# A change to a kernel

A Trainium2 kernel in raw Bass. Each change is traced through the code before it is run; then its result is given, and at the end why.

## The inputs

From the reference program:

~~~python
D_MODEL = 1024
BATCH = 1
SEQ = 256
DEPTH = 2
GDN_HEADS = D_MODEL // 256
GDN_DK = 128
GDN_DV = 128
GDN_CONV = 4
GDN_CHUNK = 64
MOBA_HEADS = D_MODEL // 128
MOBA_DH = 64
MOBA_BLOCK = 256
MOBA_TOPK = 3
MOBA_QCHUNK = 32
ROPE_DIMS = MOBA_DH // 4
ROPE_THETA = 500000.0
GDN_QK_W = GDN_HEADS * GDN_DK
GDN_V_W = GDN_HEADS * GDN_DV
MOBA_W = MOBA_HEADS * MOBA_DH
D_MIX = GDN_V_W + MOBA_W
IN_SPLITS = (GDN_QK_W, GDN_QK_W, GDN_V_W, GDN_HEADS, GDN_HEADS, GDN_V_W, MOBA_W, MOBA_W, MOBA_W)
N_IN = sum(IN_SPLITS)
D_FF = 256 * ((8 * D_MODEL // 3 + 255) // 256)
FFN_CONV = 3
DEEPNORM_ALPHA = (2 * DEPTH) ** 0.25
DEEPNORM_BETA = (8 * DEPTH) ** -0.25
LN_EPS = 1e-5
NORM_EPS = 1e-6
GRID_W = 64
CTX_LEN = 256
N_MIXERS = 2
RET_HEADS = 4
RET_QK_DIM = D_MODEL // RET_HEADS
RET_V_DIM = 2 * D_MODEL // RET_HEADS
RET_CHUNK = 128
NAT_HEAD_DIM = 32
NAT_HEADS = D_MODEL // NAT_HEAD_DIM
NAT_WIN_ROWS = 8
NAT_WIN_COLS = 16
MLP_HIDDEN = 4 * D_MODEL
ROPE_BASE = 10000.0
def setup_inputs(seed=0):
    out = dict(first_inputs(seed))
    for name, value in second_inputs(seed + 1).items():
        if name != "x":
            out[name + "_2"] = value
    return out
def setup_inputs(seed=0):
    import zlib
    import numpy as np
    out = dict(_drawn_inputs(seed))
    spreads = {}
    factors = {'gdn_norm_g': 8.0, 'ffn_conv_b': 8.0, 'ada_b_2': 3.209, 'nat_rpb_2': 64.0}
    for name, (base, spread) in spreads.items():
        noise = np.random.default_rng([zlib.crc32(name.encode()), seed]).standard_normal(out[name].shape)
        drawn = base * np.exp(spread * noise) if base else spread * noise
        out[name] = jnp.asarray(drawn.astype(out[name].dtype))
    for name, factor in factors.items():
        out[name] = (out[name] * factor).astype(out[name].dtype)
    return out
~~~

## The kernel

This version passes the check below. Parts that the changes do not touch are left out, as marked.

~~~python
from contextlib import ExitStack, contextmanager
import concourse.bass as bass
from concourse import mybir
F32 = mybir.dt.float32
F32R = mybir.dt.float32r
ALU = mybir.AluOpType
ACT = mybir.ActivationFunctionType
AX_X = mybir.AxisListType.X
P = 128
D = 1024
KT = D // P
SEQ = 256
NT = SEQ // P
# ... lines 14 to 16 left out
HG, CHUNK = 4, 64
N_CHUNKS = SEQ // CHUNK
HM, DH = 8, 64
D_FF = 2816
FT = D_FF // P
COL_A, COL_Z, COL_QB = 1536, 1544, 2056
# ... lines 23 to 25 left out
GRID_W = 64
RAW_SLOTS, SPLIT_SLOTS, UNIT = 4, 2, 2048
# ... lines 28 to 35 left out
C_MISC = C_NAT + GRID_W
C_FOLD = C_MISC + 2
C_REV = C_FOLD + 24
C_SEL = C_REV + P
C_END = C_SEL + 39
# ... lines 41 to 128 left out
class Lane:
    def __init__(self, name, eng):
        self.name, self.eng = name, eng
        self.made, self.used, self.loop, self.unit = {}, {}, None, 0
    def _value(self, kind, counts, sem):
# ... lines 134 to 137 left out
        step = per.get(f"{kind} {sem}", 0)
        return counts[sem] + i * step if step else counts[sem]
    def gives(self, sem, by=1):
        self.made[sem] = self.made.get(sem, 0) + by
        return by
    def takes(self, sem, by=1):
        self.used[sem] = self.used.get(sem, 0) + by
        return self._value("used", self.used, sem)
    def beyond(self, sem, ahead):
        return self._value("used", self.used, sem) + ahead
# ... lines 148 to 150 left out
    def turns(self, key, n):
# ... lines 152 to 154 left out
        before = {f"{kind} {sem}": v for kind, counts in kinds for sem, v in counts.items()}
# ... lines 156 to 160 left out
        for kind, counts in kinds:
            for sem, v in counts.items():
                if v != before.get(f"{kind} {sem}", 0):
                    found[f"{kind} {sem}"] = v - before.get(f"{kind} {sem}", 0)
                    counts[sem] += (n - 1) * found[f"{kind} {sem}"]
        assert found == per, (key, found)
def build(nc, a, out):
    with ExitStack() as ctx:
        held = {}
        def on(name):
            if name not in held:
                held[name] = ctx.enter_context(nc.semaphore(name))
            return held[name]
        def tensors(scope):
            return lambda name, shape, dt=F32: scope.enter_context(nc.sbuf_tensor(name, [P] + shape, dt))
        sb = tensors(ctx)
        cst = sb("cst", [C_END])
        raw = sb("raw", [RAW_SLOTS, UNIT])
        w_hi = sb("w_hi", [SPLIT_SLOTS, UNIT], F32R)
        w_lo = sb("w_lo", [SPLIT_SLOTS, UNIT], F32R)
        xs = sb("xs", [NT, D])
        rows = sb("rows", [3, P])
        par = sb("par", [3, P])
        rows2 = sb("rows2", [2, P])
        par2 = sb("par2", [2, P])
# ... lines 186 to 191 stand in the diff
        cs = sb1("cs", [KT, 54])
        sb1("edge1", [8])
        xt_hi = sb1("xt_hi", [KT, SEQ], F32R)
        xt_lo = sb1("xt_lo", [KT, SEQ], F32R)
# ... lines 196 to 199 left out
        v_beta = sa("v_beta", [NT, 512])
        k_bg = sa("k_bg", [NT, 512])
        k_dec = sa("k_dec", [NT, 512])
        kn = sa("kn", [HG, SEQ])
        dec_y = sa("dec_y", [NT, 512])
        d_inc = sa("d_inc", [NT, 512])
        d_beta = sa("d_beta", [NT, 512])
        a_mat = sa("a_mat", [NT, 512])
        attn = sa("attn", [NT, 512])
        att2 = sa("att2", [2, NT, 512])
        x_inv = sa("x_inv", [NT, 512])
# ... lines 211 to 216 left out
        qk_t = sa("qk_t", [2 * HM // 2, SEQ])
        pm = sa("pm", [2, 384])
        pm_t = sa("pm_t", [2, 384])
        rot = pm_t[:, :, :].rearrange("p b c -> p (b c)")[:, 0:512].rearrange("p (i t h c) -> p i t h c", i=4, t=NT,
# ... lines 221 to 226 stand in the diff
        squares = att2[:, :, :, :].rearrange("p a t n -> p (a t n)").rearrange("p (f c) -> p f c", f=8)
        m_lev = [attn[:, :, 0:HG * CHUNK], attn[:, :, HG * CHUNK:2 * HG * CHUNK]]
        pa.close()
        pb = ExitStack()
        sbb = tensors(pb)
        h_hi = sbb("h_hi", [FT, SEQ], F32R)
        h_lo = sbb("h_lo", [FT, SEQ], F32R)
# ... lines 234 to 293 left out
        ps = [ctx.enter_context(nc.psum_tensor(f"ps{i}", [P, 512], F32)) for i in range(8)]
        V, A, G, T = nc.vector, nc.scalar, nc.gpsimd, nc.tensor
        ident = cst[:, C_ID:C_ID + P]
        ones = cst[:, C_ONE:C_ONE + P]
# ... lines 298 to 302 left out
            return ap.unsqueeze(1).to_broadcast([P, n, ap.shape[1]])
        def fetch(sp, halves):
            s = sp.unit % RAW_SLOTS
            sp.unit += 1
            sp.eng.wait_ge(on("w_split"), sp.takes("w_split"))
# ... lines 308 to 328 stand in the diff
            v = w.rearrange("(k p) n -> p k n", p=P)
            return [v[:, :, bass.ds(c, P)] for c in (c0, c1)]
        def rows_unit(w, k0, c0, n_k=4, width=512):
            v = w.rearrange("(k p) n -> p k n", p=P)
            h = n_k // 2
            return [v[:, bass.ds(k0 + h * j, h), bass.ds(c0, width)] for j in range(2)]
        def split_hi(act):
            s, t = act.unit % RAW_SLOTS, act.unit % SPLIT_SLOTS
            act.unit += 1
# ... lines 338 to 341 left out
            for h in range(2):
                w = slice(h * UNIT // 2, (h + 1) * UNIT // 2)
                nc.scalar.activation(w_hi[:, t, w], raw[:, s, w], ACT.Copy).then_inc(on("w_hi"), act.gives("w_hi"))
        def split_lo_half(dve, h):
            s, t = dve.unit % RAW_SLOTS, dve.unit % SPLIT_SLOTS
            dve.unit += h
# ... lines 348 to 350 left out
        def split_lo(dve):
            split_lo_half(dve, 0)
            split_lo_half(dve, 1).then_inc(on("w_split"), dve.gives("w_split"))
        def unit_slot(pe):
            t = pe.unit % SPLIT_SLOTS
            pe.unit += 1
            pe.eng.wait_ge(on("w_split"), pe.takes("w_split"))
# ... lines 358 to 366 left out
        def release(pe, bank=7):
            t = (pe.unit - 1) % SPLIT_SLOTS
            T.matmul(ps[bank][:, 508:510], w_hi[:, t, 0:P], w_hi[:, t, 0:2], start=True, stop=True).then_inc(
# ... lines 370 to 381 left out
        def up_unit_early(pe, outs, x_hi, x_lo, sem, behind_norm):
# ... lines 383 to 387 left out
            pe.eng.wait_ge(on("w_hi"), 2 * (both - RAW_SLOTS) - 1)
# ... lines 389 to 398 left out
            else:
                pe.eng.wait_ge(on("w_split"), both)
            for k in range(KT):
                T.matmul(outs[0], w_lo[:, t, k * P:(k + 1) * P], x_hi[:, k, :], start=False, stop=k == KT - 1)
            pe.eng.wait_ge(on("w_split"), both)
# ... lines 404 to 423 left out
        def out_held(pe):
            held = {}
            for t in range(NT):
                x = slice(t * P, (t + 1) * P)
                for c in range(2):
# ... lines 429 to 437 left out
                    last.then_inc(on("y_ps"), pe.gives("y_ps"))
        def down_by_tile(pe):
            pe.eng.wait_ge(on("h"), pe.takes("h", 2))
            hi, lo = unit_slot(pe)
            for t in range(NT):
# ... lines 443 to 450 left out
                last.then_inc(on("y_ps"), pe.gives("y_ps"))
        def down_held(pe):
            held = {}
            for t in range(NT):
                x = slice(t * P, (t + 1) * P)
                for n in range(2):
# ... lines 457 to 460 left out
                    for j in range(2):
                        f = FT - 4 + 2 * n + j
                        for c in range(2):
                            w = slice(j * D + c * 512, j * D + (c + 1) * 512)
                            first, last = three(ps[2 * c + t][:, :], h_hi[:, f, x], h_lo[:, f, x], hi[:, w], lo[:, w],
                                                False, n == j == 1)
                            if j == c == 0 and t == n:
                                begun(pe, first)
# ... lines 469 to 496 stand in the diff
        UNIT_BANK = (0, 4, 5)
        def mixer_steps():
            head = ["gram", ("mt", 0), "vt", ("mt", 1), "turn", ("mt", 2), ("mt", 3)]
            attention = {("y", 1): ("ma", 0), ("y", 2): ("mb", 0), ("x", 2): ("mc", 0),
                         ("y", 3): ("ma", 1), ("y", 4): ("mb", 1), ("x", 4): ("mc", 1),
                         ("y", 5): ("ma", 2), "uw": ("mb", 2), ("ws", 0): ("mc", 2),
                         ("ov", 0): ("ma", 3), ("ws", 1): ("mb", 3), ("ov", 1): ("mc", 3)}
            rule = [(part, n) for n in range(1, 6) for part in "yx"] + ["uw"]
            for n in range(N_CHUNKS):
                early = [[], [], ["oa"], ["oc"]][n]
                rule += [("ws", n)] + [(part, 0) for part in early] + [("ov", n)]
                if n == 2:
                    rule += [("ob", 0)]
            rule += [("out", 0), ("oa", 1), ("ob", 1), ("oc", 1), ("out", 1)]
            order = head
            for step in rule:
                order += [step] + ([attention[step]] if step in attention else [])
            return order
        def hs(h):
            return slice(h * P, (h + 1) * P)
# ... lines 517 to 520 left out
        def pe_start(pe):
            pe.eng.wait_ge(on("warm"), pe.takes("warm"))
            pe_warm(3)
            pe.eng.wait_ge(on("ident_in"), pe.takes("ident_in", 16))
            for t in range(NT):
                pe.eng.wait_ge(on(f"x_in{t}"), pe.takes(f"x_in{t}", 16))
                for k in range(KT):
                    ins = T.transpose(ps[2 * t + k // 4][:, hs(k % 4)], xs[:, t, k * P:(k + 1) * P], ident)
                ins.then_inc(on("xnt_ps"), pe.gives("xnt_ps"))
# ... lines 530 to 536 stand in the diff
                ins = T.transpose(ps[6][:, hs(n)], rows[:, n, :], ident)
            ins.then_inc(on("par_ps"), pe.gives("par_ps"))
        def pe_params2(pe):
            pe.eng.wait_ge(on("rows2_in"), pe.takes("rows2_in", 80))
            for n in range(2):
                ins = T.transpose(ps[7][:, hs(n)], rows2[:, n, :], ident)
            ins.then_inc(on("par2_ps"), pe.gives("par2_ps"))
        def pe_mixer(pe, l):
            for u in range(6):
# ... lines 546 to 554 left out
                if u == 0:
                    up_unit_early(pe, outs, xt_hi, xt_lo, "qkv_ps", l > 0)
                else:
                    up_unit(pe, outs, xt_hi, xt_lo, "qkv_ps")
                if u == 0:
# ... lines 560 to 565 stand in the diff
                if n == 1:
                    pe.eng.wait_ge(on("conv"), pe.takes("conv", 3))
# ... lines 568 to 573 stand in the diff
                        pe_step(pe, "kn")
                if n == 2:
                    pe.eng.wait_ge(on("tok_out"), pe.takes("tok_out", 4))
                if n < 3:
                    pe_step(pe, EARLY[n])
                if n == 2:
                    pe.eng.wait_ge(on("tok_out"), pe.takes("tok_out", 2))
# ... lines 581 to 594 stand in the diff
            pe.eng.wait_ge(on("mix_rule"), pe.takes("mix_rule", 2))
            out_held(pe)
            release(pe, 0)
        def pe_sums_end(pe):
            pe.eng.wait_ge(on("sums_row"), pe.takes("sums_row"))
            for t in range(NT):
                ins = T.matmul(ps[7][:, 320 + 16 * t:336 + 16 * t], sums_row[:, t * P:(t + 1) * P],
                               cst[:, C_FOLD:C_FOLD + 16], start=True, stop=True)
            ins.then_inc(on("ss_ps"), pe.gives("ss_ps"))
        def pe_step(pe, step):
            name, n = step if isinstance(step, tuple) else (step, 0)
            if name == "ss":
                pe.eng.wait_ge(on("lay_in"), pe.takes("lay_in", 64))
                pe.eng.wait_ge(on("sq"), pe.takes("sq", 4))
                for x in (xt_hi, xt_lo):
                    for k in range(KT):
                        T.matmul(ps[7][32 * (k % 4):32 * (k % 4) + 32, 64:64 + SEQ], ab[:, k, :], x[:, k, :].bitcast(F32),
                                 start=x is xt_hi and k < 4, stop=False)
                for f in range(8):
                    ins = T.matmul(ps[7][32 * (f % 4):32 * (f % 4) + 32, 64:64 + SEQ],
                                   cst[:, C_SEL + 7 - f:C_SEL + 39 - f], squares[:, f, :], start=False, stop=f >= 4)
                ins.then_inc(on("sums_ps"), pe.gives("sums_ps"))
            elif name == "gsum":
# ... lines 618 to 623 left out
                for t in range(NT):
                    T.matmul(ps[t][:, :], cst[:, C_BD:C_BD + P], dec_y[:, t, :], start=True, stop=True).then_inc(
# ... lines 626 to 646 left out
            elif name == "gram":
                for t in range(NT):
                    pe.eng.wait_ge(on("kn"), pe.takes("kn"))
# ... lines 650 to 656 left out
            elif name == "y":
                for t in range(NT):
                    pe.eng.wait_ge(on("x_inv"), pe.takes("x_inv"))
# ... lines 660 to 683 left out
            elif name == "uw":
                pe.eng.wait_ge(on("k_bg"), pe.takes("k_bg", 2))
# ... lines 686 to 700 left out
            elif name == "ws":
                t, half, other = n // 2, half_of(n % 2), half_of(1 - n % 2)
# ... lines 703 to 707 left out
                for h in range(HG):
                    ws = T.matmul(ps[4][other, hs(h)], w_t[:, h, tok], state[:, hs(h)], start=True, stop=True)
                    os_ = T.matmul(ps[t][half, hs(h)], qkv[:, h, tok], state[:, hs(h)], start=True, stop=True)
                ws.then_inc(on("ws_ps"), pe.gives("ws_ps"))
                os_.then_inc(on("os_ps"), pe.gives("os_ps"))
            elif name == "ov":
                t, lo = n // 2, CHUNK * (n % 2)
                half = slice(lo, lo + CHUNK)
# ... lines 716 to 769 left out
        def pe_norm(pe, src, bank=4, fold=False):
# ... lines 771 to 784 left out
        def pe_ffn(pe, l):
# ... lines 786 to 793 left out
            for j in range(FT // 2 - (2 if l + 1 < DEPTH else 1)):
# ... lines 795 to 809 left out
            else:
                down_by_tile(pe)
            if l + 1 == DEPTH:
                pe.eng.wait_ge(on("c_hi"), pe.takes("c_hi", NT))
            release(pe)
# ... lines 815 to 825 stand in the diff
            fetch_ada(sp, l, range(ADA_FIRST, ADA_UNITS))
            for c in range(2):
                after_ada(sp, l, c + 1)
                fetch(sp, rows_unit(w_out, 0, 512 * c))
# ... lines 830 to 832 left out
            with sp.turns("up", (FT - 2) // 4) as i:
# ... lines 834 to 836 left out
            for j in range(FT // 2):
                fetch(sp, rows_unit(w_down, 2 * j, 0, n_k=2, width=D))
        def pool_start(pool):
            G.memset(rows[:, :, :], 0.0).then_inc(on("p_step"), pool.gives("p_step"))
            G.memset(rows2[:, :, :], 0.0).then_inc(on("p_step"), pool.gives("p_step"))
            G.memset(cs[:, :, :], 0.0).then_inc(on("cs_zero"), pool.gives("cs_zero"))
# ... lines 843 to 857 left out
        def pool_params(pool, l):
# ... lines 859 to 863 left out
            def load(dst, src, sem="rows_in"):
                e.dma_start(dst, src).then_inc(on(sem), pool.gives(sem, 16))
# ... lines 866 to 885 left out
        def pool_mixer(pool, l):
# ... lines 887 to 889 left out
            for step in [*EARLY, *mixer_steps()]:
# ... lines 891 to 893 left out
                if name == "ss":
                    pool.eng.wait_ge(on("pow_in"), pool.takes("pow_in"))
                    G.tensor_tensor(gp[:, 64:80], gp[:, 64:80],
                                             cst[:, C_MISC:C_MISC + 1].to_broadcast([P, 16]), ALU.pow).then_inc(
                                                 on("pow_out"), pool.gives("pow_out"))
                elif name == "turn":
                    pool.eng.wait_ge(on("x_inv"), pool.takes("x_inv", NT))
# ... lines 901 to 903 left out
                    for t in range(NT):
# ... lines 905 to 907 left out
                        ins.then_inc(on("k_bg"), pool.gives("k_bg"))
# ... lines 909 to 912 left out
                elif name == "ob":
                    pool.eng.wait_ge(on("pow_in"), pool.takes("pow_in"))
                    at = 176 + 4 * n
                    G.tensor_tensor(gp[:, at:at + 4], gp[:, at:at + 4],
                                             cst[:, C_MISC:C_MISC + 1].to_broadcast([P, 4]), ALU.pow).then_inc(
# ... lines 918 to 922 left out
        def pool_norm(pool):
            for t in range(NT):
# ... lines 925 to 929 left out
                G.tensor_tensor(small[:, c:c + 1], small[:, c:c + 1],
                                         cst[:, C_MISC:C_MISC + 1], ALU.pow).then_inc(
                                             on("pow_out"), pool.gives("pow_out"))
        def act_copy(dst, src):
            return A.activation(dst, src, ACT.Copy)
        def act_start(act):
            act.started = 0
            act.used["w_used"] = 1
            for t in range(NT):
                act.eng.wait_ge(on("xnt_ps"), act.takes("xnt_ps"))
                for g in range(2):
                    act_copy(xt_hi[:, 4 * g:4 * g + 4, t * P:(t + 1) * P], heads(ps[2 * t + g][:, :], 4)).then_inc(
# ... lines 942 to 944 left out
        def act_params2(act):
            act.eng.wait_ge(on("par2_ps"), act.takes("par2_ps"))
            act_copy(par2[:, :, :], ps[7][:, 0:2 * P]).then_inc(on("par2"), act.gives("par2"))
            act.eng.wait_ge(on("par2"), act.given("par2"))
            act.eng.wait_ge(on("cs_zero"), act.takes("cs_zero"))
            A.activation(cs[:, :, 22:24], par2[:, 0, 64:80].rearrange("p (n k) -> p k n", n=2), ACT.Silu).then_inc(
                on("cs_in"), act.gives("cs_in"))
        def act_mixer(act, l):
            act.eng.wait_ge(on("par_ps"), act.takes("par_ps"))
            act_copy(par[:, :, :], ps[6][:, 0:3 * P]).then_inc(on("par"), act.gives("par"))
# ... lines 955 to 972 left out
            for n in range(4):
                if n < 3:
                    split_hi(act)
                else:
                    act_step(act, "kn")
                act.eng.wait_ge(on("proj_ps"), act.takes("proj_ps"))
                for t in range(NT):
                    src = ps[PROJ_BANK[n] + t][:, :]
                    if n == 0:
                        ins = A.activation(silu_z[:, t, :], src, ACT.Silu)
                    elif n == 3:
                        ins = act_copy(v_tok[:, t, :], src)
# ... lines 985 to 990 stand in the diff
            for step in mixer_steps():
                if step == ("x", 5):
                    split_hi(act)
                    split_hi(act)
                if step == ("out", 0):
                    act.eng.wait_ge(on("ada_used"), ADA_UNITS * (l + 1))
                    act_copy(ada_row, ps[5][:, :]).then_inc(on("ada_row"), act.gives("ada_row"))
                if step == ("out", 1):
                    split_hi(act)
                act_step(act, step)
            split_hi(act)
        def act_step(act, step):
            name, n = step if isinstance(step, tuple) else (step, 0)
            if name == "ss":
                act.eng.wait_ge(on("sums_ps"), act.takes("sums_ps"))
                act_copy(sums_row, ps[7][:, 64:64 + SEQ]).then_inc(on("sums_row"), act.gives("sums_row"))
# ... lines 1007 to 1030 left out
            elif name == "kn":
                for t in range(NT):
                    act.eng.wait_ge(on("rule_ps"), act.takes("rule_ps"))
                    act_copy(kn[:, :, t * P:(t + 1) * P], heads(ps[4 + 2 * t][:, :], HG)).then_inc(
                        on("kn"), act.gives("kn"))
            elif name == "y":
                for t in range(NT):
                    act.eng.wait_ge(on("yy_ps"), act.takes("yy_ps"))
                    act_copy(dec_y[:, t, 0:HG * CHUNK], ps[2 + t][:, 0:HG * CHUNK]).then_inc(on("yy"), act.gives("yy"))
            elif name == "uw":
# ... lines 1041 to 1045 left out
                for t in range(NT):
                    act.eng.wait_ge(on("rule_ps"), act.takes("rule_ps"))
                    act_copy(d_inc[:, t, :], ps[2 + t][:, :]).then_inc(on("uw"), act.gives("uw"))
            elif name == "out":
                act.eng.wait_ge(on("rule_ps"), act.takes("rule_ps"))
                act_copy(xt_hi[:, 0:HG, n * P:(n + 1) * P], heads(ps[n][:, :], HG)).then_inc(
# ... lines 1052 to 1065 left out
            elif name == "mb":
                for b in range(2):
                    act.eng.wait_ge(on("att_ps"), act.takes("att_ps"))
                    act_copy(pm_t[:, b, :], ps[6 + b][:, 0:3 * P]).then_inc(on("prob_t"), act.gives("prob_t"))
            elif name == "mc":
                for b in range(2):
                    r = slice(DH * b, DH * b + DH)
                    act.eng.wait_ge(on("att_ps"), act.takes("att_ps"))
                    act_copy(xt_hi[r, 4 + n, :], ps[6 + b][r, 0:2 * P]).then_inc(on("a_hi"), act.gives("a_hi"))
# ... lines 1075 to 1080 left out
        def act_norm(act, hi, bank=4):
            for t in range(NT):
                for g in range(2):
                    act.eng.wait_ge(on("xnt_ps"), act.takes("xnt_ps"))
                    act_copy(hi[:, 4 * g:4 * g + 4, t * P:(t + 1) * P], heads(ps[bank + 2 * t + g][:, :], 4)).then_inc(
                        on("x_hi"), act.gives("x_hi"))
            split_hi(act)
        def act_norm_mods(act, hi, gain, bias, fine):
            for t in range(NT):
                act.eng.wait_ge(on("xnt_ps"), act.takes("xnt_ps"))
                for g in range(2):
# ... lines 1092 to 1096 left out
                    act_copy(hi[:, 4 * g:4 * g + 4, t * P:(t + 1) * P], fine[:, t, 4 * g:4 * g + 4, :]).then_inc(
                        on("x_hi"), act.gives("x_hi"))
        def act_context(act, t):
# ... lines 1100 to 1105 left out
            act_copy(zt_hi[:, :, t * P:(t + 1) * P], xf1[:, t, :, :]).then_inc(on("c_hi"), act.gives("c_hi"))
        def act_ffn(act, l):
            def up(j, f):
                act.eng.wait_ge(on("up_ps"), act.takes("up_ps"))
                b = ps[4 + j % 4]
                for g in range(2):
                    A.activation(hid[:, j % 4, g, :], b[:, g * SEQ:(g + 1) * SEQ], ACT.Identity,
                                 scale=par[:, 1, bass.ds(f + FT * g, 1)],
                                 bias=par[:, 1, bass.ds(f + 44 + FT * g, 1)]).then_inc(
# ... lines 1115 to 1121 left out
            def up_end(j, f):
                act.eng.wait_ge(on("gated"), act.takes("gated"))
                act_copy(h_hi[:, bass.ds(f, 1), :], hid[:, j % 4, 1:2, :]).then_inc(on("h_hi"), act.gives("h_hi"))
            for j in range(2):
                up(j, j)
            with act.turns("up", (FT - 2) // 4) as i:
                for j in range(2, 6):
                    up(j, 4 * i + j)
            up_end(FT - 1, FT - 1)
            for n in range(FT // 2):
                if n + (2 if l + 1 < DEPTH else 1) < FT // 2:
                    split_hi(act)
                if l + 1 == DEPTH:
                    if n == 3:
                        act.eng.wait_ge(on("coef"), act.takes("coef"))
                        act_gates(act, (0, 1))
                    if n in (5, 7):
# ... lines 1139 to 1145 stand in the diff
                    dve.eng.wait_ge(on("x_hi"), dve.takes("x_hi"))
                    x = (slice(None), slice(4 * g, 4 * g + 4), slice(t * P, (t + 1) * P))
                    V.tensor_tensor(xt_lo[x], heads(ps[2 * t + g][:, :], 4), xt_hi[x].bitcast(F32),
                                            ALU.subtract).then_inc(on("xT"), dve.gives("xT"))
            for _ in range(SPLIT_SLOTS):
                split_lo(dve)
        def taps(dve, dst, src, weights):
            for d, w in enumerate(weights, 1):
                V.scalar_tensor_tensor(dst[:, d:SEQ], src[:, 0:SEQ - d], w, dst[:, d:SEQ], ALU.mult, ALU.add).then_inc(
                    on("v_step"), dve.gives("v_step"))
                dve.eng.wait_ge(on("v_step"), dve.given("v_step"))
        def dve_mixer(dve, l):
            dve.eng.wait_ge(on("par"), dve.takes("par"))
            for u in range(6):
                b = ps[UNIT_BANK[u % 3]]
                dve.eng.wait_ge(on("tap"), dve.takes("tap", 2))
                for g in range(2):
                    f = 2 * u + g
                    dst, src = qkv[:, f, :], b[:, g * SEQ:(g + 1) * SEQ]
# ... lines 1165 to 1205 left out
        def dve_step(dve, step):
# ... lines 1207 to 1249 left out
            elif name == "gsum":
# ... lines 1251 to 1263 left out
                for t in range(NT):
# ... lines 1265 to 1268 left out
                    tt(heads(d_beta[:, t, 0:HG * CHUNK], HG), heads(ps[t][:, HG * CHUNK:2 * HG * CHUNK], HG),
                       over_heads(cst[:, C_STRC:C_STRC + CHUNK], HG), ALU.mult).then_inc(
# ... lines 1271 to 1289 left out
            elif name == "gram":
# ... lines 1291 to 1294 left out
                for t in range(NT):
                    xi, xti, a_t = x_inv[:, t, own], xt_inv[:, t, own], att2[:, 0, t, own]
                    dve.eng.wait_ge(on("gram_ps"), dve.takes("gram_ps"))
                    tt(a_t, ps[t][:, own], d_beta[:, t, own], ALU.mult).then_inc(on("v_step"), dve.gives("v_step"))
# ... lines 1299 to 1302 left out
                    tt(heads(xi, HG), heads(xi, HG), id4, ALU.add).then_inc(on("x_inv"), dve.gives("x_inv"))
                    tt(att2[:, 1, t, own], ps[2 + t][:, own], d_inc[:, t, own], ALU.mult).then_inc(
# ... lines 1305 to 1310 left out
            elif name == "x":
                own = slice(0, HG * CHUNK)
                dve.eng.wait_ge(on("x_inv"), dve.given("x_inv"))
                dve.eng.wait_ge(on("xt_inv"), dve.given("xt_inv"))
                for t in range(NT):
# ... lines 1316 to 1318 left out
                    if n < 5:
                        tt(x_inv[:, t, own], x_inv[:, t, own], ps[t][:, own], ALU.subtract).then_inc(
                            on("x_inv"), dve.gives("x_inv"))
            elif name == "ws":
                t, half, other = n // 2, half_of(n % 2), half_of(1 - n % 2)
# ... lines 1324 to 1328 left out
                tt(a_mat[half, t, :], d_inc[other, t, :], ps[4][other, :], ALU.subtract).then_inc(
# ... lines 1330 to 1343 left out
            elif name == "oa":
# ... lines 1345 to 1350 left out
                tt(attn[:, t, :], attn[:, t, :], ps[2 + t][:, :], ALU.add).then_inc(
                    on("v_step"), dve.gives("v_step"))
            elif name == "ob":
# ... lines 1354 to 1359 left out
                tt(x_inv[:, t, :], attn[:, t, :], attn[:, t, :], ALU.mult).then_inc(
# ... lines 1361 to 1363 left out
                V.tensor_reduce(r, heads(x_inv[:, t, :], HG), AX_X, ALU.add).then_inc(
# ... lines 1365 to 1367 left out
            elif name == "oc":
# ... lines 1369 to 1373 left out
                tt(attn[:, t, :], attn[:, t, :], silu_z[:, t, :], ALU.mult).then_inc(
                    on("o_rule"), dve.gives("o_rule"))
            elif name == "out":
                t = n
                dve.eng.wait_ge(on("o_hi"), dve.takes("o_hi"))
                dst = (slice(None), slice(0, HG), slice(t * P, (t + 1) * P))
                tt(xt_lo[dst], heads(ps[t][:, :], HG), xt_hi[dst].bitcast(F32), ALU.subtract).then_inc(
                    on("mix_rule"), dve.gives("mix_rule"))
            elif name == "ma":
                for b in range(2):
                    m = 8 * b
                    dve.eng.wait_ge(on("ma_ps"), dve.takes("ma_ps"))
                    tt(pm[:, b, :], ps[6 + b][:, 0:3 * P], cst[:, C_CAUSAL:C_CAUSAL + 3 * P], ALU.add).then_inc(
# ... lines 1387 to 1431 left out
        def dve_norm(dve, n):
            bank = 4 - 4 * n
            def residual(t, c):
                dve.eng.wait_ge(on("y_ps"), dve.takes("y_ps"))
# ... lines 1436 to 1458 left out
            split_lo_half(dve, 1).then_inc(on("w_split"), dve.gives("w_split"))
            split_lo(dve)
        def dve_norm_last(dve, lo, hi, behind_sums):
            for t in range(NT):
                dve.eng.wait_ge(on("y_ps"), dve.takes("y_ps"))
# ... lines 1464 to 1481 left out
        def dve_ffn(dve, l):
            def up(j, f):
                b = ps[4 + j % 4]
                dve.eng.wait_ge(on("tap_f"), dve.takes("tap_f", 2))
                for d in (1, 2):
                    for g in range(2):
                        dst, src = hid[:, j % 4, g, :], b[:, g * SEQ:(g + 1) * SEQ]
# ... lines 1489 to 1552 left out
        def pe_turned(pe, src, banks, ends_unit=False):
# ... lines 1554 to 1559 left out
        def act_turned(act, t, banks, n):
# ... lines 1561 to 1565 left out
            for g in range(2):
# ... lines 1567 to 1571 left out
                act_copy(zt_hi[:, 4 * g:4 * g + 4, t * P:(t + 1) * P], fine[:, 4 * g:4 * g + 4, :]).then_inc(
# ... lines 1573 to 1588 left out
        def act_gates(act, streams):
            for s in streams:
                act.eng.wait_ge(on("gate_ps"), act.takes("gate_ps"))
                for j in range(2):
                    act_copy(gate_b[:, s, 512 * j:512 * j + 512], ps[4 + 2 * s + j][:, :]).then_inc(
                        on("gate_b"), act.gives("gate_b"))
        def half(c):
            return slice(512 * c, 512 * c + 512)
        def dve_ahead(dve, c, tiles):
            for t in tiles:
                V.tensor_tensor(y[:, t, half(c)], y[:, t, half(c)], gate_b[:, stream_of(t), half(c)], ALU.mult).then_inc(
# ... lines 1600 to 1604 left out
        def dve_half(dve, c, t, bank, form):
# ... lines 1606 to 1608 left out
            if form == "added":
                V.tensor_tensor(yt, yt, ps[bank][:, :], ALU.add).then_inc(on("y_add"), dve.gives("y_add"))
# ... lines 1611 to 1613 left out
            else:
                sem = "v_step" if form == "fresh" else "y_add"
                V.tensor_tensor(yt, ps[bank][:, :], gate, ALU.mult).then_inc(on(sem), dve.gives(sem))
# ... lines 1617 to 1640 left out
        def pe_down_norm4(pe, h_hi_, h_lo_, ready=None, y_banks=False):
            hi, lo = {}, {}
            def product(c, t, unit_ends=False):
                if c == 0 and ready:
                    pe.eng.wait_ge(on(ready), pe.takes(ready))
                if c == 1 and y_banks:
                    pe.eng.wait_ge(on("y_add"), pe.beyond("y_add", t + 1))
# ... lines 1648 to 1702 left out
        def pool_powers(pool, tiles):
            for t in tiles:
                pool.eng.wait_ge(on("pow_in"), pool.takes("pow_in"))
                c = 32 * (t % 2) + 16
                G.tensor_tensor(small[:, c:c + 1], small[:, c:c + 1], cst[:, C_MISC:C_MISC + 1], ALU.pow).then_inc(
# ... lines 1708 to 1785 left out
        def pe_head(pe, first_head=False, last_head=False):
# ... lines 1787 to 1837 left out
            else:
                down_unit(pe, rt_hi, rt_lo, ALL, ALL, ready="rt")
                down_unit(pe, rt_hi, rt_lo, ALL, ALL)
                pe.eng.wait_ge(on("y_add"), pe.beyond("y_add", 4))
# ... lines 1842 to 1850 left out
        def act_head(act):
# ... lines 1852 to 1858 left out
            for n in range(2):
                act.eng.wait_ge(on("proj_ps"), act.takes("proj_ps"))
                for f in range(2):
                    act_copy(rqk[:, n, f, 0:SEQ], ps[2 * n + f][:, 0:SEQ]).then_inc(
# ... lines 1863 to 1865 left out
            for t in ALL:
                act_copy(rv[:, t, :], ps[4 + t][:, :]).then_inc(on("rv"), act.gives("rv"))
# ... lines 1868 to 1872 left out
            for t in ALL:
                act.eng.wait_ge(on("rt_ps"), act.takes("rt_ps"))
                act_copy(rt_hi[:, :, t * P:(t + 1) * P], heads(ps[4 + t][:, :], 4)).then_inc(
# ... lines 1876 to 1984 left out
        def pool_ret(pool):
            with pool.turns("ret", RH):
                pool.eng.wait_ge(on("pow_in"), pool.takes("pow_in"))
                G.tensor_tensor(r_stat[:, :, 8], r_stat[:, :, 8],
                                         cst[:, C_MISC:C_MISC + 1].to_broadcast([P, 4]), ALU.pow).then_inc(
# ... lines 1990 to 1995 left out
        def mlp_program(lane, key, step):
            first, turn, last = mlp_order()
# ... lines 1998 to 2009 left out
        def sp_mlp(sp, l):
            w1, w2 = a["mlp_w1_2"][l], a["mlp_w2_2"][l]
            def step(what, b, c):
# ... lines 2013 to 2021 left out
        def pe_mlp(pe, l, tiles):
# ... lines 2023 to 2042 left out
            def step(what, b, c):
# ... lines 2044 to 2064 left out
        def act_mlp(act, tiles):
            streams = sorted({stream_of(t) for t in tiles})
            n_tok = len(tiles) * P
            def step(what, b, c):
                for j in range(2):
                    if what == "up":
# ... lines 2071 to 2075 left out
                        for f in range(2):
                            act.eng.wait_ge(on("hm"), act.takes("hm"))
                            act_copy(hh_hi[:, b, 2 * j + f, 0:n_tok], hm[:, 2 * j + f, 0:n_tok]).then_inc(
# ... lines 2079 to 2085 left out
        def dve_mlp(dve, tiles):
            n_tok = len(tiles) * P
            streams = sorted({stream_of(t) for t in tiles})
            def step(what, b, c):
# ... lines 2090 to 2158 left out
        def pool_nat(pool):
# ... lines 2160 to 2162 left out
            for f in range(NF):
                b = f % 2
                for h in range(4):
# ... lines 2166 to 2168 left out
                    G.tensor_tensor(nb_win[:, b, h, :, :], nb_win[:, b, h, :, :],
                                    over_heads(cst[:, C_NAT:C_NAT + GRID_W], 6), ALU.add).then_inc(
                                        on("n_bias"), pool.gives("n_bias"))
        def nb_windows(lane, f, heads_=(0, 1, 2, 3)):
            rpb = a["nat_rpb_2"]
            for h in heads_:
                for half in range(2):
                    src = bass.AP(rpb.tensor, (4 * f + h) * 15 * 31 + (5 - half) * 31 + 15 - (GRID_W - 1),
                                  [[1, GRID_W], [31, 6], [1, GRID_W]])
                    lane.eng.dma_start(nb_win[half * GRID_W:(half + 1) * GRID_W, f % 2, h, :, :], src).then_inc(
# ... lines 2179 to 2270 left out
        def act_nat(act):
            for c in range(2):
# ... lines 2273 to 2277 left out
                for t in ALL:
                    act_copy(nv[:, t, 512 * c:512 * c + 512], ps[4 * c + t][:, :]).then_inc(
                        on("nv"), act.gives("nv"))
            for f in range(NF):
                split_hi(act)
                act.eng.wait_ge(on("nqk_ps"), act.takes("nqk_ps"))
                src = ps[2 * (f % 2)][:, 0:SEQ].rearrange("p (g c) -> p g c", c=GRID_W)[:, :, ::-1]
# ... lines 2285 to 2544 left out
~~~

## The check

Each version is built for the chip and then run in the instruction-level simulator with its race detector on. The run must end, and the outputs must be finite and agree with the reference within bounds. A version can fail by a data race, a semaphore race, a deadlock, NaN or inf, wrong values, a read of memory that it has not written, or a refusal by the build. The simulator fills memory that was never written with NaN and refuses most reads of bytes that still belong to an earlier tile.

## Change 1, to the kernel above

~~~diff
--- before.py
+++ after.py
@@ -186,6 +186,7 @@
         mod = sb("mod", [DEPTH, 48, 2])
         coef = sb("coef", [7, 2, KT])
         small = sb("small", [64])
+        ada_ahead = sb("ada_ahead", [512])
         one = ExitStack()
         sb1 = tensors(one)
         lay = sb1("lay", [136 + 32 * KT])
@@ -221,6 +222,9 @@
                                                                                   h=HM)
         ms = sa("ms", [16])
         ada_row = k_tok[:, 0, :]
+        ada_home = [[b[:, :, :].rearrange("p t n -> p (t n)") for b in pair]
+                    for pair in ((v_beta, k_bg), (k_dec, kn.rearrange("p (t h) n -> p t (h n)", t=NT)), (d_inc, d_beta),
+                                 (a_mat, attn))]
         sums_row = k_tok[:, 1, 0:SEQ]
         ab = lay[:, 136:136 + 32 * KT].rearrange("p (k n) -> p k n", n=32)
         w_t = d_beta[:, :, :].rearrange("p t (h c) -> p (t h c)", h=4).rearrange("p (h c) -> p h c", h=HG)
@@ -308,21 +312,28 @@
             for n, src in enumerate(halves):
                 dst = raw[:, s, n * 1024:(n + 1) * 1024].rearrange("p (k c) -> p k c", k=src.shape[1])
                 sp.eng.dma_start(dst, src).then_inc(on(f"raw_full{s}"), sp.gives(f"raw_full{s}", 16))
+        def load_ada(sp, l, n, homes):
+            full = f"ada_full{n % RAW_SLOTS}"
+            for dst, src in zip(homes, rows_unit(a["ada_w_2"][l], 4 * (n % 2), 512 * (n // 2))):
+                sp.eng.dma_start(dst.rearrange("p (k c) -> p k c", k=2), src).then_inc(on(full), sp.gives(full, 16))
+        def fetch_ada_ahead(sp, l, n):
+            if n >= RAW_SLOTS:
+                sp.eng.wait_ge(on("ada_used"), ADA_UNITS * l + n - RAW_SLOTS + 1)
+            load_ada(sp, l, n, ada_home[n % RAW_SLOTS])
         def fetch_ada(sp, l, units):
             for n in units:
-                s, u = sp.unit % RAW_SLOTS, ADA_UNITS * l + n
-                assert s == ada_slot(u), (s, u)
+                s, m = sp.unit % RAW_SLOTS, n - ADA_AHEAD
+                assert s == ada_slot(ADA_UNITS * l + n), (s, l, n)
                 sp.unit += 1
-                if n < RAW_SLOTS:
-                    sp.eng.wait_ge(on("w_split"), sp.beyond("w_split", n + 1))
+                if m < RAW_SLOTS:
+                    sp.eng.wait_ge(on("w_split"), sp.beyond("w_split", m + 1))
+                    sp.eng.wait_ge(on("ada_used"), ADA_UNITS * l + n - RAW_SLOTS + 1)
                 elif ADA_FIRST + 2 <= n < ADA_FIRST + RAW_SLOTS:
                     sp.eng.wait_ge(on("w_split"), sp.beyond("w_split", n - ADA_FIRST + 1))
                 else:
                     held = n - RAW_SLOTS if n < ADA_FIRST or n >= ADA_FIRST + RAW_SLOTS else n - 2
                     sp.eng.wait_ge(on("ada_used"), ADA_UNITS * l + held + 1)
-                for half, src in enumerate(rows_unit(a["ada_w_2"][l], 4 * (n % 2), 512 * (n // 2))):
-                    dst = raw[:, s, half * 1024:(half + 1) * 1024].rearrange("p (k c) -> p k c", k=2)
-                    sp.eng.dma_start(dst, src).then_inc(on(f"ada_full{u % RAW_SLOTS}"), 16)
+                load_ada(sp, l, n, [raw[:, s, half * 1024:(half + 1) * 1024] for half in range(2)])
         def after_ada(sp, l, n):
             sp.eng.wait_ge(on("ada_used"), ADA_UNITS * (l + 1) - RAW_SLOTS + n)
         def cols_unit(w, c0, c1):
@@ -469,28 +480,39 @@
                             if n == j == 1:
                                 last.then_inc(on("y_ps"), pe.gives("y_ps"))
         ADA_UNITS = 24
-        ADA_AT = {"begin": 1, ("mt", 1): 1, "turn": 1, ("mt", 3): 3, ("x", 1): 2, ("mb", 0): 1, ("mc", 0): 1, ("ma", 1): 1,
-                  ("x", 3): 2, ("mb", 1): 1, ("mc", 1): 1, ("ma", 2): 1, ("x", 5): 1, ("mb", 2): 1, ("mc", 2): 1,
-                  ("ma", 3): 1, ("ws", 1): 1, ("mc", 3): 1, ("ws", 2): 1, ("ov", 2): 1}
+        ADA_AHEAD = 8
+        AHEAD_AT = {3: 2, 4: 1, 5: 1, 6: 1, 7: 1, 8: 1, 9: 1}
+        ADA_AT = {"begin": 1, "turn": 1, ("mt", 3): 2, ("x", 1): 1, ("mb", 0): 1, ("mc", 0): 1, ("ma", 1): 1,
+                  ("x", 3): 1, ("mb", 1): 1, ("mb", 2): 1, ("mc", 2): 1, ("ma", 3): 1, ("ws", 1): 1, ("mc", 3): 1,
+                  ("ws", 2): 1}
         ADA_FIRST = 16
         def ada_slot(u):
-            n = u % ADA_UNITS
-            return (14 + u // ADA_UNITS * (18 + FT + FT // 2) + u + (2 if n >= ADA_FIRST else 0)) % RAW_SLOTS
+            l, n = u // ADA_UNITS, u % ADA_UNITS
+            m = n - ADA_AHEAD
+            return (14 + l * (18 + FT + FT // 2 + ADA_UNITS - ADA_AHEAD) + m + (2 if n >= ADA_FIRST else 0)) % RAW_SLOTS
         def pe_ada(pe, n):
             for _ in range(n):
-                u, j = pe.atom, pe.atom % 2
-                g, s = pe.atom % ADA_UNITS // 2, ada_slot(pe.atom)
+                n, j = pe.atom % ADA_UNITS, pe.atom % 2
+                g, ahead = n // 2, n < ADA_AHEAD
+                bank = ps[6] if ahead else ps[5]
+                if ahead:
+                    halves = ada_home[n % RAW_SLOTS]
+                else:
+                    s = ada_slot(pe.atom)
+                    halves = [raw[:, s, half * 1024:(half + 1) * 1024] for half in range(2)]
+                full = f"ada_full{n % RAW_SLOTS}"
                 pe.atom += 1
-                pe.eng.wait_ge(on(f"ada_full{u % RAW_SLOTS}"), 32 * (u // RAW_SLOTS + 1))
+                pe.eng.wait_ge(on(full), pe.takes(full, 32))
                 for k in range(4):
-                    ins = T.matmul(ps[5][32 * k:32 * k + 32, :], cs[:, 4 * j + k, 22 - 2 * g:54 - 2 * g],
-                                   raw[:, s, 512 * k:512 * k + 512], start=g == j == 0,
-                                   stop=g == ADA_UNITS // 2 - 1 and j == 1)
+                    ins = T.matmul(bank[32 * k:32 * k + 32, :], cs[:, 4 * j + k, 22 - 2 * g:54 - 2 * g],
+                                   halves[k // 2][:, 512 * (k % 2):512 * (k % 2) + 512], start=n in (0, ADA_AHEAD),
+                                   stop=n in (ADA_AHEAD - 1, ADA_UNITS - 1))
                 ins.then_inc(on("ada_used"), 1)
         def pe_fold(pe):
             for f in range(4):
-                ins = T.matmul(ps[3][:, 24 * f:24 * f + 24], ada_row[:, hs(f)], cst[:, C_FOLD:C_FOLD + 24],
-                               start=True, stop=True)
+                for row in (ada_ahead, ada_row):
+                    ins = T.matmul(ps[3][:, 24 * f:24 * f + 24], row[:, hs(f)], cst[:, C_FOLD:C_FOLD + 24],
+                                   start=row is ada_ahead, stop=row is ada_row)
             ins.then_inc(on("fold_ps"), pe.gives("fold_ps"))
         EARLY = ("ss", "gate", "gsum")
         PROJ_BANK = (2, 0, 4, 2)
@@ -530,7 +552,7 @@
             pe_warm(4)
         def pe_warm(n):
             for _ in range(n):
-                T.matmul(ps[6][:, :], a_mat[:, 0, 0:P], a_mat[:, 0, :], start=True, stop=True)
+                T.matmul(ps[6][:, :], x_inv[:, 0, 0:P], x_inv[:, 0, :], start=True, stop=True)
         def pe_params(pe):
             pe.eng.wait_ge(on("rows_in"), pe.takes("rows_in", 16 * 8))
             for n in range(3):
@@ -560,6 +582,7 @@
                     pe_params(pe)
                     if l == 0:
                         pe_params2(pe)
+                pe_ada(pe, AHEAD_AT.get(u, 0))
             if l == 0:
                 pe.eng.wait_ge(on("cst_in"), pe.takes("cst_in", 16))
             for n in range(4):
@@ -568,6 +591,7 @@
                 for j in range(2):
                     rows_product(pe, [[ps[PROJ_BANK[n] + t][:, :]] for t in range(NT)], xt_hi, xt_lo,
                                  range(4 * j, 4 * j + 4), j == 0, j == 1, "proj_ps" if j else None)
+                    pe_ada(pe, AHEAD_AT.get(6 + 2 * n + j, 0))
                     if n == 1 and j == 0:
                         pe_sums_end(pe)
                     if n == 3 and j == 0:
@@ -581,14 +605,14 @@
                     pe_step(pe, "kt")
             pe.eng.wait_ge(on("gate_act"), pe.takes("gate_act", 4))
             release(pe)
-            assert sum(ADA_AT.get(step, 0) for step in ["begin", *mixer_steps()]) == ADA_UNITS
+            assert sum(ADA_AT.get(step, 0) for step in ["begin", *mixer_steps()]) == ADA_UNITS - ADA_AHEAD
             pe_ada(pe, ADA_AT["begin"])
             pe.eng.wait_ge(on("tok_out"), pe.takes("tok_out", 2))
             for step in mixer_steps()[:-1]:
                 pe_step(pe, step)
                 pe_ada(pe, ADA_AT.get(step, 0))
             pe.eng.wait_ge(on("mix_att"), pe.takes("mix_att"))
-            pe.eng.wait_ge(on("ada_row"), pe.takes("ada_row"))
+            pe.eng.wait_ge(on("ada_row"), pe.takes("ada_row", 2))
             for c in range(2):
                 rows_product(pe, [[ps[4 + 2 * c + t][:, :]] for t in range(NT)], xt_hi, xt_lo, range(4, 8), True,
                              False, None, behind_first=(lambda: pe_step(pe, ("out", 1))) if c == 1 else None)
@@ -815,11 +839,18 @@
         def sp_layer(sp, l):
             w_in, w_out, w_up, w_down = a["w_in"][l], a["w_out"][l], a["w_up"][l], a["w_down"][l]
             for u in range(6):
+                if u == 4:
+                    if l:
+                        sp.eng.wait_ge(on("y_ps"), sp.takes("y_ps", 8))
+                    for n in range(RAW_SLOTS):
+                        fetch_ada_ahead(sp, l, n)
                 fetch(sp, cols_unit(w_in, 256 * u, 256 * u + P))
-            for c0 in (COL_Z, COL_QB, COL_QB + 512, COL_QB + 1024):
+            for n, c0 in enumerate((COL_Z, COL_QB, COL_QB + 512, COL_QB + 1024)):
                 for j in range(2):
                     fetch(sp, rows_unit(w_in, 4 * j, c0))
-            fetch_ada(sp, l, range(ADA_FIRST))
+                    for m in {(1, 1): (4, 5), (2, 0): (6,), (2, 1): (7,)}.get((n, j), ()):
+                        fetch_ada_ahead(sp, l, m)
+            fetch_ada(sp, l, range(ADA_AHEAD, ADA_FIRST))
             for c in range(2):
                 sp.eng.wait_ge(on("ada_used"), ADA_UNITS * l + ADA_FIRST - RAW_SLOTS + c + 1)
                 fetch(sp, rows_unit(w_out, 4, 512 * c))
@@ -985,6 +1016,9 @@
                     else:
                         ins = act_copy(qk_tok[:, t, HM * (n - 1):HM * n, :], heads(src, HM))
                     ins.then_inc(on("tok_out"), act.gives("tok_out"))
+                if n == 1:
+                    act.eng.wait_ge(on("ada_used"), ADA_UNITS * l + ADA_AHEAD)
+                    act_copy(ada_ahead[:, :], ps[6][:, :]).then_inc(on("ada_row"), act.gives("ada_row"))
                 if n < 3:
                     split_hi(act)
                     act_step(act, EARLY[n])
@@ -1139,7 +1173,7 @@
                         act_context(act, (n - 5) // 2)
         def dve_start(dve):
             dve.eng.sem_inc(on("w_split"), RAW_SLOTS)
-            V.memset(a_mat[:, 0, :], 0.0).then_inc(on("warm"), dve.gives("warm"))
+            V.memset(x_inv[:, 0, :], 0.0).then_inc(on("warm"), dve.gives("warm"))
             for t in range(NT):
                 dve.eng.wait_ge(on("xnt_ps"), dve.takes("xnt_ps"))
                 for g in range(2):
~~~

### Trace

1. Hunks in order.
- `ada_ahead`, [512] fp32, is added to the permanent scope.
- `ada_home` gives four pairs of 4 KiB views: `v_beta`/`k_bg`, `k_dec`/`kn`, `d_inc`/`d_beta`, `a_mat`/`attn`.
- `load_ada` and `fetch_ada_ahead` are new; `fetch_ada` counts from `ADA_AHEAD`.
- `ADA_AHEAD = 8`, and `AHEAD_AT`, `ADA_AT` and `ada_slot` are new or altered.
- `pe_ada` picks `ps[6]` or `ps[5]` and uses `takes(full, 32)`.
- `pe_fold` sums two rows into `ps[3]`.
- `pe_warm` and its memset move from `a_mat` to `x_inv`.
- `pe_mixer` gains calls, and `ada_row` is taken by 2.
- `sp_layer` loads units 0..3 at u = 4, behind 8 of `y_ps` when l > 0, and units 4..7 among the projections.
- ACT copies `ps[6]` to `ada_ahead` at n = 1.

2. Counts. `AHEAD_AT` sums to 2+1+1+1+1+1+1 = 8. `ADA_AT` now gives begin 1, turn 1, ("mt",3) 2, then twelve single atoms: 16. The assertion `ADA_UNITS - ADA_AHEAD` wants 16, and it holds.

3. Raw ring. In layer 0, `sp.unit` is 6 + 8 = 14 at unit 8, and `ada_slot(8)` is 14 % 4 = 2. Unit 15 is ring unit 21. Two `w_out` units take 22 and 23. Unit 16 is 14+8+2 = 24, slot 0, as the formula gives. A layer uses 14+8+2+8+2+22+11 = 67 ring units, and the formula's stride is 18+22+11+16 = 67. Do ACT and DVE, whose `unit` counts only weights, still name the right slot? The ada blocks are now 8 and 8, both multiples of 4 (16 and 8 before), so the modulo is unchanged.

4. Overwrites in `raw`. Unit 8 goes over weight 10, which is freed at w_split = 4+11 = 15, and `beyond(…, m + 1)` is 14+1. Unit 12 replaces unit 8 and waits for ada_used 9. The `w_out` unit 22 replaces unit 12 (ring 18) and waits for 13. Unit 16 replaces ring 20, atom 14, and waits for 15. Unit 18 replaces ring 22, which frees at w_split 19 = 16+3. Unit 19 needs 20 in the same way. The last ada unit, 23, waits for ada_used 20. Every trip is covered.

5. Semaphores `ada_full`. Can two loads on one semaphore be in flight? Unit 4 waits for ada_used 1, and units 8..11 wait for ada_used 5..8 by the added line. Each +32 is consumed before the next begins. Unit 18 has only a w_split wait, but unit 17 on the same queue has already waited for ada_used 16, which covers atom 14. `takes(full, 32)` gives 32, 64, … per slot; 24 is a multiple of 4, so layer 1 continues at 224.

6. Supply of the early atoms. PE does atoms 0 and 1 after u = 3; SP loads them before fetching weight 4, with no w_split wait. Atom 4 follows weight 6. SP loads it after fetching weight 9, which needs w_split 10, i.e. weights 0..5 split; PE has already used weight 6. Atom 6 follows weight 8 and its load is behind weight 10's fetch, needing weight 6 split. Atom 7 follows weight 9 and its load is behind weight 11, needing weight 7 split. No cycle. In layer 1 SP waits for 8 of `y_ps`: `out_held` gives 4 and the layer-0 down product gives 4, from weights fetched earlier.

7. Home bytes. Who else touches them during atoms 0..7? `kn` is written by ACT at n = 3 after `rule_ps`, and PE's `kn` step comes after atom 7. The printed `d_beta` write in `gsum` uses PE's product, issued at n = 2. `k_bg` is written by Pool after `x_inv`, and `a_mat` in the printed `ws` code, both in the rule. `attn` serves the levels and outputs. The first writers of `v_beta`, `k_dec` and `d_inc` stand in omitted lines. The old warm-up read `a_mat`; it now reads and memsets `x_inv[:, 0, :]`, ordered by `warm`. `x_inv` is not a home.

8. Layer 1 homes may lie over `h_hi`/`h_lo`, since `pb` opens after `pa.close()`. The eighth `y_ps` comes from the last down matmul. The Trainium skill's page "TensorE: Matmul & The Clock Gate" states that matmuls complete in program order, so all reads of h are over, and the h writers precede them. Whether the layer-end norm has scratch in that arena is in omitted lines.

9. `kn.rearrange` yields p, 2, (2·256), which is contiguous; the flattening then gives 1024 elements. `load_ada` splits each view as k = 2, c = 512, matching half a unit. `halves[k // 2]` with offset 512·(k % 2) reads the same order as the old `512 * k`.

10. `ps[6]`. `par` is read from it by ACT. DVE waits for `par` before its taps, and atom 0 follows the reuse of bank 0 at u = 3; the bank wait itself is in omitted lines. Units and projections use banks 0, 4, 5 and 2/3, 0/1, 4/5, 2/3; sums use 7. The next printed use is the `kn` product read from `ps[4 + 2 * t]`, hence `ps[6]`. Is ACT's copy over by then? PE takes the n = 2 `tok_out` pair first, issued after `ada_ahead`'s copy on ACT, a strict FIFO queue. That order is carried by the later completion. The `gate` step's bank is not printed.

11. Accumulation. Atom 0 starts all four quadrants of `ps[6]`, and atoms 1..7 add. Atom 8 starts `ps[5]`. The skill's page "PSUM — Partial Sum Buffer" says a first matmul clears its bank in the quadrants written; each quadrant gets its own here. The zero columns of `cs` leave rows 8..31 of each quadrant exactly zero in `ps[6]`, and rows 0..7 zero in `ps[5]`. `pe_fold` adds them pairwise, finishing f before f+1 clears the bits. Values agree.

12. `cs`. Atom 0 reads it from u = 3 on, much earlier than "begin". ACT writes it in `act_params2`, behind `par2_ps` from u = 0. PE's wait on `cs_in`, and the place of that ACT call, are both unprinted. This stays open, without evidence of a missing order.

13. `ada_row`. Two gives per layer on ACT and one take of 2; the second give waits for ada_used 24(l+1). Both copies precede the fold.

14. Later atoms. Atom 18 moves from ("mc",2) to ("mb",2), before ("ws",0). Its load needs `w_out` weight 14 split. ACT splits it at ("x",5), and its data needs only ada_used 13, reached at ("mb",0). If DVE splits near ("x",5) there is no cycle; its place is omitted. Atom 17 needs ada_used 16, reached at ("ma",1).

15. Space grows by 2 KiB per partition; the total cannot be formed.

16. Weighing. No printed line gives a fault. The riskiest new access is the layer-1 DMA into arena bytes, closed for h by `sp.takes("y_ps", 8)`; next are the `cs` read at u = 3 and the earlier atom 18. The forecast is a pass, with a race as the leading alternative.

Verdict before the run: it passes the check (chance of passing: 70 in 100).

### Result

The version passed the check. It also gave the right result on a Trainium2 chip.

## Why change 1 passed

A near version failed with a data race:

~~~text
RaceCondition: Single-core race (core 0)
WRITE(a_mat) without proper synchronization with prior op READ(a_mat) which is PE instruction #21, but this WRITE is only synchronized with PE instructions through #0. The current op is SDMA packets on HWDGE queue of SP (qSPDynamicHW) engines 0,1,2,3,4,5,6,7,8,9,10,11,12,13,14,15 (#17 on engine 0).
Prior Instruction I-6850 :  PE Matmult out=[dt.float32@ps6_set:[[512, 128], [1, 512]]] in=[dt.float32@a_mat_set:[[1024, 128], [1, 512]], dt.float32@a_mat_set:[[1024, 128], [1, 128]]] start_tensor_calc=True stop_tensor_calc=True tile_size=(128, 128) tile_position=(0, 0) 
[cut]
~~~

From that version to this one:

~~~diff
--- before.py
+++ after.py
@@ -484,5 +484,5 @@
         AHEAD_AT = {3: 2, 4: 1, 5: 1, 6: 1, 7: 1, 8: 1, 9: 1}
         ADA_AT = {"begin": 1, "turn": 1, ("mt", 3): 2, ("x", 1): 1, ("mb", 0): 1, ("mc", 0): 1, ("ma", 1): 1,
-                  ("x", 3): 1, ("mb", 1): 1, ("mc", 1): 1, ("x", 5): 1, ("mb", 2): 1, ("ma", 3): 1, ("ws", 1): 1,
+                  ("x", 3): 1, ("mb", 1): 1, ("mb", 2): 1, ("mc", 2): 1, ("ma", 3): 1, ("ws", 1): 1, ("mc", 3): 1,
                   ("ws", 2): 1}
         ADA_FIRST = 16
@@ -553,5 +553,5 @@
         def pe_warm(n):
             for _ in range(n):
-                T.matmul(ps[6][:, :], a_mat[:, 0, 0:P], a_mat[:, 0, :], start=True, stop=True)
+                T.matmul(ps[6][:, :], x_inv[:, 0, 0:P], x_inv[:, 0, :], start=True, stop=True)
         def pe_params(pe):
             pe.eng.wait_ge(on("rows_in"), pe.takes("rows_in", 16 * 8))
@@ -1174,5 +1174,5 @@
         def dve_start(dve):
             dve.eng.sem_inc(on("w_split"), RAW_SLOTS)
-            V.memset(a_mat[:, 0, :], 0.0).then_inc(on("warm"), dve.gives("warm"))
+            V.memset(x_inv[:, 0, :], 0.0).then_inc(on("warm"), dve.gives("warm"))
             for t in range(NT):
                 dve.eng.wait_ge(on("xnt_ps"), dve.takes("xnt_ps"))
~~~

The most exposed access is the layer-0 DMA into the homes. At `u == 4`, `fetch_ada_ahead` skips its `ada_used` wait for n = 0..3, and the `y_ps` wait applies only `if l:`. The four weight fetches before it take `w_split` 1..4, all met by `dve.eng.sem_inc(on("w_split"), RAW_SLOTS)`. Nothing printed there makes SP wait for PE, and home 3 is `(a_mat, attn)`.

The near version warmed PE up from `a_mat`. Its message names that pair: a PE matmul with output `ps6` reading `a_mat`, and an SP queue write of `a_mat` synchronized with PE only "through #0". The rule comes from the message: a DMA write needs an order behind an earlier engine read. `warm` orders only the memset before the matmuls. Here `x_inv[:, 0, 0:P], x_inv[:, 0, :]` and the memset of `x_inv[:, 0, :]` take the warm-up out of every home, so no such pair exists.

`ADA_AT` differs as well. The near version put atom 18 at `("mc", 1)`, before `("x", 5)`, where ACT appears to split the weight that unit 18's load waits for (`w_split` 19). A deadlock is likely there, not run. This version has atom 18 at `("mb", 2)`.

The trace in hindsight. The forecast was right. Step 7 decided it: "`x_inv` is not a home"; step 6 had noted that the loads of atoms 0 and 1 carry "no w_split wait". The two were not joined into the unordered layer-0 write, and step 16 ranked the layer-1 DMA first.

Step 14 is false in "ada_used 13, reached at ("mb",0)": atom 12 is at `("x", 1)`, so 13 is reached there, and `("mb", 0)` brings 14. Its placing of atom 18 at `("mb", 2)` after the split at `("x", 5)` is right and closes the near version's likely second fault.

Steps 7, 8, 10, 12 and 14 left doubts on unprinted lines: first home writers, norm scratch, the wait for bank 6, `cs_in`, the DVE split. The simulator pass settles these for the simulator; the chip run shows only a right result.

To carry over. When a prefetch is moved early into borrowed buffers, list the start-up readers and writers of each buffer, warm-up matmuls included, and find the wait that orders the first-layer DMA behind them. Also recheck that each consumer moved earlier stays behind the step that frees its load.
